# A change to a kernel

A Trainium2 kernel in raw Bass. Each change is traced through the code before it is run; then its result is given, and at the end why.

## The inputs

From the reference program:

~~~python
D_MODEL = 1024
BATCH = 1
SEQ = 1024
DEPTH = 1
DEC_BATCH = 8
DEC_SEQ = 16
PAST_LEN = 512
CHUNK = 64
N_META = 16
CONV_WIDTH = 3
CONV_DIM = D_MODEL
SB_HEADS = 8
SB_HEAD_DIM = D_MODEL // SB_HEADS
SB_DIM = SB_HEADS * SB_HEAD_DIM
Q_BLOCK = 128
EPS = 1e-6
SPLITS = (CONV_DIM, CONV_DIM, CONV_DIM, CONV_DIM, SB_DIM, SB_DIM, SB_DIM, SB_DIM, D_MODEL, D_MODEL)
IN_DIM = sum(SPLITS)
SPLIT_OFFSETS = [int(o) for o in np.cumsum(SPLITS)[:-1]]
kernel_name = "gated_conv_stickbreak_hybrid_step"
_drawn_inputs = setup_inputs
def setup_inputs(seed: int = 0) -> dict:
    key = jax.random.key(seed)
    ks = jax.random.split(key, 16)
    nrm = jax.random.normal
    f32 = jnp.float32
    return {
        "x_prompt": nrm(ks[0], (BATCH, SEQ, D_MODEL), f32),
        "x_sample": nrm(ks[1], (DEC_BATCH, DEC_SEQ, D_MODEL), f32),
        "cache_k": nrm(ks[2], (DEPTH, DEC_BATCH, PAST_LEN, SB_HEADS, SB_HEAD_DIM), f32),
        "cache_v": nrm(ks[3], (DEPTH, DEC_BATCH, PAST_LEN, SB_HEADS, SB_HEAD_DIM), f32),
        "state_conv": nrm(ks[4], (DEPTH, DEC_BATCH, CONV_WIDTH - 1, CONV_DIM), f32),
        "meta_tokens": nrm(ks[5], (N_META, D_MODEL), f32),
        "norm_g": 1.0 + 0.01 * nrm(ks[6], (DEPTH, D_MODEL), f32),
        "w_in": nrm(ks[7], (DEPTH, D_MODEL, IN_DIM), f32) * D_MODEL ** -0.5,
        "b_in": 0.01 * nrm(ks[8], (DEPTH, IN_DIM), f32),
        "q_norm_g": 1.0 + 0.01 * nrm(ks[9], (DEPTH, SB_HEAD_DIM), f32),
        "k_norm_g": 1.0 + 0.01 * nrm(ks[10], (DEPTH, SB_HEAD_DIM), f32),
        "conv_w": nrm(ks[11], (DEPTH, CONV_WIDTH, CONV_DIM), f32) * CONV_WIDTH ** -0.5,
        "w_conv_o": nrm(ks[12], (DEPTH, CONV_DIM, D_MODEL), f32) * CONV_DIM ** -0.5,
        "w_sb_o": nrm(ks[13], (DEPTH, SB_DIM, D_MODEL), f32) * SB_DIM ** -0.5,
        "w_o": nrm(ks[14], (DEPTH, D_MODEL, D_MODEL), f32) * D_MODEL ** -0.5,
    }
def setup_inputs(seed=0):
    import zlib
    import numpy as np
    out = dict(_drawn_inputs(seed))
    spreads = {}
    factors = {'norm_g': 3.89,
     'b_in': 4.118,
     'q_norm_g': 64.0,
     'k_norm_g': 24.748,
     'cache_k': 8.0,
     'cache_v': 8.0,
     'state_conv': 3.353}
    for name, (base, spread) in spreads.items():
        noise = np.random.default_rng([zlib.crc32(name.encode()), seed]).standard_normal(out[name].shape)
        drawn = base * np.exp(spread * noise) if base else spread * noise
        out[name] = __import__('jax').numpy.asarray(drawn.astype(out[name].dtype))
    for name, factor in factors.items():
        out[name] = (out[name] * factor).astype(out[name].dtype)
    return out
~~~

## The kernel

This version passes the check below. Parts that the changes do not touch are left out, as marked.

~~~python
from collections import namedtuple
from contextlib import ExitStack
import concourse.bass as bass
from concourse import mybir
F32 = mybir.dt.float32
F32R = mybir.dt.float32r
BF16 = mybir.dt.bfloat16
ALU = mybir.AluOpType
ACT = mybir.ActivationFunctionType
P = 128
D = 1024
KC = D // P
META, SEQ, NB, DS, PAST = 16, 1024, 8, 16, 512
HEADS, HD = 8, 128
PT = SEQ // P
SAMPLE0 = META + SEQ
TOK = SAMPLE0 + NB * DS
LIVE = TOK - META
TILES = PT + 2
# ... lines 20 to 33 left out
def split_product(pe, out, left, right, ks=range(KC)):
    (lh, ll), (rh, rl) = left, right
    for k in ks:
        pe.matmul(out, lh(k), rh(k), start=k == 0, stop=False)
        pe.matmul(out, lh(k), rl(k), start=False, stop=False)
        mm = pe.matmul(out, ll(k), rh(k), start=False, stop=k == KC - 1)
    return mm
class Group:
    pass
Programs = namedtuple("Programs", "sync gpsimd tensor scalar vector")
class Core:
    def __init__(self, nc, ctx):
        self.nc, self.ctx = nc, ctx
    def sem(self, name):
        return self.ctx.enter_context(self.nc.semaphore(name))
    def sb(self, ctx, name, shape, dt=F32):
        return ctx.enter_context(self.nc.sbuf_tensor(name, shape, dt))
HELD = {}
def hold(eng, sem, value):
    eng.wait_ge(sem, value)
    eng.sem_inc(HELD["waits_held"], 1)
class WeightTiles:
    def __init__(self, c, ctx, name, slots, per_round, after=None, rounds=0):
# ... lines 57 to 71 left out
    def start_pool(self, pool):
        pool.sem_inc(self.lo_ok, self.slots)
    def load(self, sp, i, j, src):
        s = j % self.slots
        sp.wait_ge(self.lo_ok, self.count(i, j) + 1)
        sp.dma_start(self.raw[:, s, :, :], src).then_inc(self.raw_in[s], 16)
# ... lines 78 to 82 left out
    def split_lo(self, pool, i, j):
        s = j % self.slots
        pool.wait_ge(self.hi_ok, self.count(i, j) + 1)
        pool.tensor_tensor(self.lo[:, s, :, :], self.raw[:, s, :, :], self.hi[:, s, :, :].bitcast(F32),
                           ALU.subtract).then_inc(self.lo_ok, 1)
    def ready(self, pe, i, j):
        pe.wait_ge(self.lo_ok, self.count(i, j) + 1 + self.slots)
    def product(self, pe, j, out, right, ks=range(KC)):
        s = j % self.slots
        return split_product(pe, out, (lambda k: self.hi[:, s, k, :], lambda k: self.lo[:, s, k, :]), right, ks)
def x_moving(c, c0, c1):
    return (lambda k: c.xh[:, k, c0:c1], lambda k: c.xl[:, k, c0:c1])
NORM_ORDER = [META_TILE] + list(range(PT + 1))
CHUNK_TILES = [4, 7, 10]
def front(c, d):
# ... lines 98 to 100 left out
    with ExitStack() as ctx:
# ... lines 102 to 105 left out
        last = c.sb(ctx, "last_u", [P, KC, 2 + NB * 2])
# ... lines 107 to 145 left out
    yh_ok = c.sem("yh_ok")
    yl_ok = c.sem("yl_ok")
# ... lines 148 to 171 left out
    def sync(sp, load_qkv, first_loads):
# ... lines 173 to 198 left out
        def two_blocks(i, more):
            for b in range(2):
# ... lines 201 to 204 left out
                if b and not more:
                    sp.wait_ge(yl_ok, 3 * KC)
# ... lines 207 to 265 left out
    def tensor(pe):
        def turn(p):
            n = rows[p]
            pe.wait_ge(normed, p + 1)
            for j in range(2):
                if p:
                    pe.wait_ge(lo_ok, 2 * (p - 1) + j + 1)
                for k in range(4):
                    mm = pe.transpose(c.bank_t[j][:, k * P:k * P + n],
                                      xn[0:n, p % 3, (4 * j + k) * P:(4 * j + k + 1) * P], c.ident[0:n, 0:n])
                mm.then_inc(turned, 1)
        def conv_chunk(i, j, n):
# ... lines 278 to 285 left out
            w.product(pe, j, banks[q % 2][:, 0:c1 - c0], x_moving(c, c0, c1)).then_inc(full, 1)
        pe.wait_ge(made, 3)
        for p in range(TILES):
            turn(p)
            if p == 4:
# ... lines 291 to 294 left out
                for k in range(KC):
                    mm = pe.transpose(c.bank_o[:, 128 + 16 * k:144 + 16 * k], st16[:, k * P:(k + 1) * P],
                                      c.ident[0:16, 0:16])
                mm.then_inc(small_turned, 1)
# ... lines 299 to 314 left out
        for k in range(KC):
            mm = pe.transpose(c.bank_z[0:18, k * P:(k + 1) * P], last[:, k, :], c.ident[:, :])
        mm.then_inc(last_turned, 1)
        def two_blocks(i, first):
            for j in range(6):
                b = 2 * i + j // 3
                wg.ready(pe, i, j)
                for n, (c0, c1) in enumerate(CHL):
# ... lines 323 to 326 left out
                    elif j % 3 == 1:
                        if first and j == 1 and n == 0:
                            pe.wait_ge(yl_ok, 3 * KC)
# ... lines 330 to 334 left out
                    wg.product(pe, j, g_banks[n][:, 0:c1 - c0], right).then_inc(g_full, 1)
# ... lines 336 to 338 left out
    def scalar(act, first_splits):
# ... lines 340 to 363 left out
        def one_conv(i, more):
            def rest_of_y(n):
                c0, c1 = CHL[n]
                hold(act, y_ok, 3 * i + n + 1)
                act.activation(row(yh, i, c0 - META, c1 - META),
                               yt[:, c0 - META:c1 - META], ACT.Copy).then_inc(yh_ok, 1)
# ... lines 370 to 420 left out
        act.wait_ge(yl_ok, 3 * KC)
# ... lines 422 to 424 left out
    def vector(dve):
# ... lines 426 to 433 left out
        def lo(p):
            n, (c0, c1) = rows[p], tile_cols(NORM_ORDER[p])
            for j in range(2):
                dve.wait_ge(hi_ok, 2 * p + j + 1)
                dve.tensor_tensor(c.xl[:, 4 * j:4 * j + 4, c0:c1],
                                  c.bank_t[j][:, :].rearrange("p (k n) -> p k n", k=4)[:, :, 0:n],
                                  c.xh[:, 4 * j:4 * j + 4, c0:c1].bitcast(F32), ALU.subtract).then_inc(lo_ok, 1)
# ... lines 441 to 456 left out
        with dve.Fori(0, KC) as i:
            dve.tensor_copy(us[:, :, 0:2], state[:, bass.ds(i, 1), :].rearrange("p o (b j) -> p (o b) j", j=2)
                            ).then_inc(u_ok, 1)
            for n, (c0, c1) in enumerate(CH):
# ... lines 461 to 464 left out
                mm = dve.scalar_tensor_tensor(out=up[:, c0:e], in0=banks[q % 2][:, 0:e - c0], scalar=bias("h", i),
                                              in1=cs[:, c0:e], op0=ALU.add, op1=ALU.mult)
                if n < 2:
                    mm.then_inc(d_out, 1)
            mm.then_inc(u_ok, 1)
# ... lines 470 to 476 left out
            for r in range(3):
# ... lines 478 to 482 left out
                for dst, src in pairs:
                    if r == 0:
                        dve.tensor_scalar(dst, src, wr, None, ALU.mult).then_inc(tap_ok, 1)
# ... lines 486 to 499 left out
            for n, (c0, c1) in enumerate(CHL):
# ... lines 501 to 507 left out
                dve.wait_ge(yh_ok, 3 * i + n + 1)
                dve.tensor_tensor(row(yl, i, a, b), yt[:, a:b],
                                  row(yh, i, a, b).bitcast(F32), ALU.subtract).then_inc(yl_ok, 1)
        dve.wait_ge(last_turned, 1)
        dve.tensor_copy(last_rows[:, 0:512], c.bank_z[0:18, 0:512]).then_inc(last_out, 1)
        dve.tensor_copy(last_rows[:, 512:1024], c.bank_z[0:18, 512:1024]).then_inc(last_out, 1)
        with dve.Fori(0, KC) as i:
            dve.wait_ge(m_stored, 16 * i + 16)
            for n, (c0, c1) in enumerate(CHL):
                dve.wait_ge(g_full, 9 * i + 3 + n + 1)
                dve.wait_ge(g_ok, 3 * i + n + 1)
                dve.tensor_tensor(outs[:, 0, c0 - META:c1 - META], g_banks[n][:, 0:c1 - c0],
                                  gate[:, c0 - META:c1 - META], ALU.mult).then_inc(m_ok, 1)
    def y_c_used(eng):
        eng.wait_ge(g_full, 9 * (KC - 1) + 6)
    def bank_read(eng, n):
        eng.wait_ge(s_ok, 3 * (KC - 1) + n + 1 + 3)
    def all_stored(eng):
        eng.wait_ge(stored, 32)
        eng.wait_ge(m_stored, 16 * (KC + 1))
        eng.wait_ge(s_stored, 16 * (KC + 1))
    done = Group()
    done.y_c_used, done.bank_read, done.stored = y_c_used, bank_read, all_stored
    return Programs(sync, gpsimd, tensor, scalar, vector), done
ORDER = [7, 6, 5, 4, "samples", 3, 2, 1, 0]
UNITS = len(ORDER)
# ... lines 534 to 542 stand in the diff
    items = ["meta"] + list(range(ORDER[u] + 1))
    return [items[i:i + 4] for i in range(0, len(items), 4)]
def prompt_units_before(u):
    return u - (u > SAMPLE_UNIT)
def groups_before(u):
# ... lines 548 to 554 stand in the diff
    elif slot < UNITS + 1:
        groups = [("a", slot - 1, g) for g in range(len(value_groups(slot - 1)))]
        before += groups[:2]
        if slot <= 3:
            after += [("k", 2 * slot)] + groups[2:] + [("k", 2 * slot + 1)]
        if slot > SAMPLE_UNIT and slot < UNITS:
            after += [("v", 2 * (slot - SAMPLE_UNIT - 1)), ("v", 2 * (slot - SAMPLE_UNIT - 1) + 1)]
        if slot >= 2 and nxt:
            after.append(("x", slot - 2))
        if slot == UNITS and nxt:
            after += [("x", TILES - 2), ("x", TILES - 1)]
    return before, after
def turn_plan(nxt):
# ... lines 568 to 574 stand in the diff
    cache_v = d["cache_v"][0].rearrange("b (n p) h d -> b p n h d", p=P)
    plans = {True: turn_plan(True), False: turn_plan(False)}
    wz, w3, w3h, w3l, bias3, gain, qk, v = buf.wz, buf.w3, buf.w3h, buf.w3l, buf.bias3, buf.gain, buf.qk, buf.v
    qkn, junk, ss, ms, rs, half = buf.qkn, buf.junk, buf.ss, buf.ms, buf.rs, buf.half
    beta, keep, at, ats, kc, vc, kt = buf.beta, buf.keep, buf.at, buf.ats, buf.kc, buf.vc, buf.kt
    qbd, ot, zs = buf.qbd, buf.ot, buf.zs
    y_again = w3[:, :, :].rearrange("p k e -> p (k e)")
# ... lines 582 to 584 left out
    proj_ok, proj_out = c.sem("proj_bank_full"), c.sem("proj_bank_out")
# ... lines 586 to 590 left out
    score_ok, kq_ok = c.sem("scores_ok"), c.sem("cache_scores_ok")
    keep_ok, beta_ok = c.sem("keep_ok"), c.sem("beta_ok")
# ... lines 593 to 596 left out
    qbd_ok = c.sem("q_block_ok")
    zsig_ok = c.sem("z_sig_ok")
# ... lines 599 to 604 stand in the diff
        n = plan[key]
        return FIRST_T + NT * h + n, c.bank_t[n % 2]
    def proj_bank(h, par, n):
        return FIRST_P + NPROJ * h + n, c.bank_p[(FIRST_P + par + n) % 2]
    def z_bank(h, par, n):
        if n:
            return proj_bank(h, par, n - 1)
        return FIRST_P + NPROJ * h - 1, c.bank_p[(FIRST_P + par - 1) % 2]
    def head_block(name, h):
        return bass.ds(h + OFF[name] // P, 1)
    def all_heads(eng, head):
# ... lines 616 to 628 left out
    def load_z(sp, h):
        sp.dma_start(wz.raw[:, 0, :, :], w_cols[:, :, head_block("z_s", h), :]).then_inc(wz.raw_in[0], 16)
    def first_loads(sp):
        load_bias(sp, 0, 0)
        sp.dma_start(gain[:, 0, :], d["q_norm_g"].to_broadcast([P, P])).then_inc(gain_in, 16)
        sp.dma_start(gain[:, 1, :], d["k_norm_g"].to_broadcast([P, P])).then_inc(gain_in, 16)
        load_z(sp, 0)
# ... lines 636 to 640 left out
    def first_splits(act):
        split_qkv_hi(act, 0)
    def sync(sp):
# ... lines 644 to 661 left out
        def head(h, par, pairs, nxt, nxt2):
# ... lines 663 to 667 left out
            for slot in range(UNITS):
# ... lines 669 to 675 left out
                if slot == 1 and nxt2:
                    sp.wait_ge(wz.lo_ok, h + 2 + 1)
                    load_z(sp, h + 2)
                if slot and not nxt and slot < UNITS - 1:
                    k = slot - 1
                    if k == 0:
                        sp.wait_ge(w3_lo, 4 * HEADS)
                        sp.wait_ge(y_stored, 16 * HEADS)
# ... lines 684 to 689 stand in the diff
                if slot and nxt:
                    store(h + 1, 1 - par, slot - 1)
            if nxt:
# ... lines 693 to 706 left out
        sp.wait_ge(wz.lo_ok, 1 + 1)
        load_z(sp, 1)
        for t in range(TILES):
            store(0, 0, t)
        all_heads(sp, head)
# ... lines 712 to 718 stand in the diff
            a = 1 if t == META_TILE else 0
            hold(pool, sq_ok, TILES * h + t + 1)
# ... lines 721 to 723 left out
        def split_qkv_lo(h):
            for j in range(4):
                k = slice(2 * j, 2 * j + 2)
                pool.wait_ge(w3_hi, 4 * h + j + 1)
                pool.tensor_tensor(w3l[:, k, :], w3[:, k, :], w3h[:, k, :].bitcast(F32),
                                   ALU.subtract).then_inc(w3_lo, 1)
        def head(h, par, pairs, nxt, nxt2):
            pool.wait_ge(t_out, FIRST_T + NT * h + 1)
            hold(pool, kq_ok, NB * h + 2)
            pool.tensor_copy(qbd[:, :].rearrange("p (b w) -> p b w", w=P + DS)[:, :, 0:DS],
                             qk[:, par, 0, SAMPLE0:TOK].rearrange("p (b j) -> p b j", j=DS)).then_inc(qbd_ok, 1)
            if nxt:
                split_qkv_lo(h + 1)
                rstd(h + 1, 0)
# ... lines 738 to 743 stand in the diff
        pool.memset(qbd[:, :], 0.0).then_inc(half_ok, 1)
        pool.wait_ge(half_ok, 2)
        split_qkv_lo(0)
        wz.split_lo(pool, 0, 0)
# ... lines 748 to 750 left out
    def tensor(pe):
        def project(h, t, number):
            n, (c0, c1) = rows_of(t), tile_cols(t)
            a = P if t == META_TILE else 0
            num, bank = number
            pe.wait_ge(proj_out, num + 1)
            for j in range(4):
                if t == 0:
                    pe.wait_ge(w3_lo, 4 * h + j + 1)
                mm = split_product(pe, bank[0:n, a:3 * P], (lambda k: c.xh[:, k, c0:c1], lambda k: c.xl[:, k, c0:c1]),
                                   (lambda k: w3h[:, k, a:3 * P], lambda k: w3l[:, k, a:3 * P]), (2 * j, 2 * j + 1))
            mm.then_inc(proj_ok, 1)
        def turn_rows(h, t, number):
            n = rows_of(t)
            num, bank = number
# ... lines 766 to 768 left out
            else:
                pe.wait_ge(t_out, num + 1)
                pe.transpose(bank[:, 0:P], qkn[0:n, t % 2, 0:P], c.ident[0:n, 0:n])
            pe.transpose(bank[:, P:P + n], qkn[0:n, t % 2, P:2 * P], c.ident[0:n, 0:n]).then_inc(t_full, 1)
        def silu_gate(h, n, number, between=None):
            c0, c1 = CHL[n]
            num, bank = number
# ... lines 776 to 785 stand in the diff
                pe.matmul(c.bank_z[:, 0:P], qk[:, par, 0, SAMPLE0:TOK], qk[:, par, 1, SAMPLE0:TOK],
                          start=True, stop=False)
                pe.matmul(c.bank_z[:, 0:P], c.identb[:, :], c.mask_s[:, :], start=False, stop=True).then_inc(score_ok, 1)
# ... lines 789 to 799 stand in the diff
        def turn_cache(h, par, plan, b):
            num, bank = turn_bank(h, plan, ("k", b))
            pe.wait_ge(k_in[b % 2], 16 * (NB // 2 * h + b // 2 + 1))
            pe.wait_ge(t_out, num + 1)
            for n in range(PAST // P):
                mm = pe.transpose(bank[:, n * P:(n + 1) * P], kc[:, b % 2, n, :], c.ident[:, :])
            mm.then_inc(t_full, 1)
# ... lines 807 to 812 left out
        def turn_a(h, par, plan, u, g):
            slot = (par + u) % 2
            num, bank = turn_bank(h, plan, ("a", u, g))
            if g == 0:
                pe.wait_ge(a_ok, UNITS * h + u + 1)
            pe.wait_ge(t_out, num + 1)
            for m, item in enumerate(value_groups(u)[g]):
                if item == "meta":
                    src, n = beta[:, slot, 0:META], META
                elif item == "new":
                    src, n = beta[:, slot, PAST:PAST + P], P
                else:
                    a = item * P + (0 if u == SAMPLE_UNIT else META)
                    src, n = beta[:, slot, a:a + P], P
                mm = pe.transpose(bank[0:n, m * P:(m + 1) * P], src, c.ident[:, :])
            mm.then_inc(t_full, 1)
        def weigh(h, par, plan, u, g):
# ... lines 830 to 833 left out
            for m, item in enumerate(groups[g]):
                t = META_TILE if item == "meta" else item
                n = rows_of(t)
                mm = pe.matmul(c.bank_o[:, 0:P], v[0:n, par, t, :], at[0:n, gg % 2, m * P:(m + 1) * P],
                               start=g == 0 and m == 0, stop=g == len(groups) - 1 and m == len(groups[g]) - 1)
            mm.then_inc(pv_ok, 1)
        def cache_values(h, par, plan, b):
            num, bank = turn_bank(h, plan, ("v", b))
            pe.wait_ge(t_out, num + 1)
            pe.wait_ge(t_out, turn_bank(h, plan, ("a", SAMPLE_UNIT, 1))[0] + 1 + 2)
# ... lines 844 to 846 left out
            for n in range(PAST // P):
                mm = pe.matmul(bank[:, 0:DS], vc[:, b % 2, n, :], ats[:, n * P + b * DS:n * P + (b + 1) * DS],
                               start=False, stop=n == PAST // P - 1)
            mm.then_inc(t_full, 1)
        def head(h, par, pairs, nxt, nxt2):
            plan = plans[nxt]
            pe.wait_ge(t_out, FIRST_T + NT * h + 2)
# ... lines 854 to 906 left out
    def scalar(act):
        def squares(h, t):
            n, s = rows_of(t), t % 2
            act.wait_ge(rows_ok, TILES * h + t + 1)
            for j in range(1 if t == META_TILE else 0, 2):
                mm = act.activation(junk[0:n, j, :], qkn[0:n, s, j * P:(j + 1) * P], ACT.Square,
                                    accum_out=ss[0:n, s, j:j + 1])
            mm.then_inc(sq_ok, 1)
        def copy_rows(q, t, number):
            n, (c0, c1) = rows_of(t), tile_cols(t)
            num, bank = number
            act.wait_ge(t_full, num + 1)
            if t == META_TILE:
                act.activation(qk[:, q, 1, c0:c1], bank[:, P:P + n], ACT.Copy).then_inc(t_out, 1)
# ... lines 921 to 923 left out
        def sigmoids(slot, parts, first, second):
            for m, (dst, scale, sem) in enumerate([(keep, -SCALE, first), (beta, SCALE, second)]):
                for n, (a, e, z) in enumerate(parts):
                    mm = act.activation(dst[:, slot, a:e], z, ACT.Sigmoid, scale=scale)
                if sem is not None:
                    mm.then_inc(sem, 1)
        def betas(h, par, u, plan):
            slot, w = (par + u) % 2, width(u)
            act.wait_ge(score_ok, UNITS * h + u + 1)
            if u == SAMPLE_UNIT:
# ... lines 934 to 939 stand in the diff
            sigmoids(slot, [(META, w, c.bank_z[:, 0:w - META])], keep_ok, beta_ok)
        def copy_cache_k(h, plan, b):
            num, bank = turn_bank(h, plan, ("k", b))
            act.wait_ge(t_full, num + 1)
            act.wait_ge(kq_ok, NB * h + b + 1)
            act.activation(kt[:, b % 2, :], bank[:, :], ACT.Copy).then_inc(t_out, 1)
        def copy_a(h, plan, u, g):
            items, gg = value_groups(u)[g], groups_before(u) + g
            num, bank = turn_bank(h, plan, ("a", u, g))
            act.wait_ge(t_full, num + 1)
            if u == SAMPLE_UNIT:
                a, n = (PAST, P) if items == ["new"] else (0, PAST)
                act.activation(ats[:, a:a + n], bank[:, 0:n], ACT.Copy).then_inc(t_out, 1)
                return
            act.wait_ge(pv_ok, NGROUPS * h + gg + 1)
# ... lines 955 to 958 left out
            act.activation(at[:, gg % 2, a:len(items) * P], bank[:, a:len(items) * P], ACT.Copy).then_inc(t_out, 1)
        def copy_o(h, plan, b):
            num, bank = turn_bank(h, plan, ("v", b))
            act.wait_ge(t_full, num + 1)
            act.activation(ot[:, SEQ + b * DS:SEQ + (b + 1) * DS], bank[:, 0:DS], ACT.Copy).then_inc(t_out, 1)
        def z_sigmoid(h, n, number):
            c0, c1 = CHL[n]
            num, bank = number
# ... lines 967 to 969 left out
        def split_y_hi(k, src):
            act.activation(c.xh[:, k, 0:LIVE], src, ACT.Copy).then_inc(yh_ok, 1)
        def head(h, par, pairs, nxt, nxt2):
# ... lines 973 to 985 left out
            if nxt:
# ... lines 987 to 989 left out
            for slot in range(1, UNITS + 1):
                before, after = slot_steps(slot, nxt)
                if slot < UNITS:
# ... lines 993 to 1000 stand in the diff
                if nxt:
                    squares(h + 1, slot - 1)
                if slot == 1 and nxt:
                    wz.split_hi(act, h + 1, 0)
                if not nxt and slot < UNITS - 1:
                    k = slot - 1
                    act.wait_ge(y_in[k % 2], 16 * (k // 2 + 1))
                    split_y_hi(k, y_again[:, (k % 2) * LIVE:(k % 2 + 1) * LIVE])
            if nxt:
# ... lines 1010 to 1014 left out
            else:
                for n, (a, e) in enumerate(LIVE_CHUNKS):
                    act.wait_ge(y_ok, HEADS + n)
                    act.activation(c.xh[:, HEADS - 1, a:e], ot[:, a:e], ACT.Copy).then_inc(yh_ok, 1)
        act.sem_inc(t_out, 2)
        act.sem_inc(beta_ok, 1)
# ... lines 1021 to 1030 left out
    def vector(dve):
        def rows(h, q, pairs, t, number):
            n, s = rows_of(t), t % 2
            a = P if t == META_TILE else 0
            num, bank = number
            dve.wait_ge(proj_ok, num + 1)
# ... lines 1037 to 1044 left out
        def normalise(h, t):
            n, s = rows_of(t), t % 2
            dve.wait_ge(rstd_ok, TILES * h + t + 1)
            for j in range(1 if t == META_TILE else 0, 2):
                mm = dve.scalar_tensor_tensor(out=qkn[0:n, s, j * P:(j + 1) * P], in0=qkn[0:n, s, j * P:(j + 1) * P],
                                              scalar=rs[0:n, s, j:j + 1], in1=gain[0:n, j, :],
                                              op0=ALU.mult, op1=ALU.mult)
            mm.then_inc(norm_ok, 1)
        def sticks(h, par, u):
            slot, w, n = (par + u) % 2, width(u), UNITS * h + u
            dve.wait_ge(keep_ok, n + 1)
# ... lines 1056 to 1059 left out
            dve.wait_ge(beta_ok, n + 1 + 1)
            dve.tensor_tensor(beta[:, slot, 0:w - 1], beta[:, slot, 0:w - 1], keep[:, slot, 1:w],
                              ALU.mult).then_inc(a_ok, 1)
        def take_o(h, u):
            if u == SAMPLE_UNIT:
# ... lines 1065 to 1067 left out
            a = ORDER[u] * P
            dve.wait_ge(pv_ok, NGROUPS * h + groups_before(u + 1) + 2)
            dve.tensor_copy(ot[:, a:a + P], c.bank_o[:, 0:P]).then_inc(o_out, 1)
        def z_silu(h, n, number):
            c0, c1 = CHL[n]
            z = zs[:, c0 - META:c1 - META]
            dve.wait_ge(zsig_ok, 3 * h + n + 1)
# ... lines 1075 to 1083 stand in the diff
            for n in (1, 2):
                z_silu(h, n, z_bank(h, par, n))
            for slot in range(1, UNITS + 1):
                if slot < UNITS:
                    sticks(h, par, slot)
                if nxt:
                    rows(h + 1, 1 - par, pairs + par, slot - 1, proj_bank(h, par, 2 + slot - 1))
# ... lines 1091 to 1099 stand in the diff
                dve.tensor_tensor(ot[:, a:e], zs[:, a:e], ot[:, a:e], ALU.mult).then_inc(y_ok, 1)
            if nxt:
                rows(h + 1, 1 - par, pairs + par, TILES - 1, proj_bank(h, par, 2 + TILES - 1))
                normalise(h + 1, TILES - 1)
                z_silu(h + 1, 0, proj_bank(h, par, 2 + TILES))
            else:
# ... lines 1106 to 1112 stand in the diff
        for t in range(TILES):
            rows(0, 0, 0, t, (t, c.bank_p[t % 2]))
            normalise(0, t)
# ... lines 1116 to 1122 stand in the diff
    heads.load_qkv, heads.first_loads, heads.first_splits = load_qkv, first_loads, first_splits
    heads.raw_y_split, heads.y_split = raw_y_split, y_split
    return Programs(sync, gpsimd, tensor, scalar, vector), heads
def merge_and_output(c, d, e):
    so_cols = d["w_sb_o"][0].rearrange("(k p) (n e) -> p k n e", p=P, e=P)
    o_cols = d["w_o"][0].rearrange("(k p) (n e) -> p k n e", p=P, e=P)
    x_tiles = d["x_prompt"][0].rearrange("(t p) (n e) -> p t n e", p=P, e=P)
# ... lines 1130 to 1133 left out
    ROUNDS = KC // 2
    w, mh, ml, sg, m1, xt, yt, yo = e.w, e.mh, e.ml, e.sg, e.m1, e.xt, e.yt, e.yo
    wo = w.continued(ROUNDS, 2)
# ... lines 1137 to 1146 left out
    stored = [c.sem(f"y_stored{s}") for s in range(2)]
    so_banks = [c.bank_p[0], c.bank_p[1], c.bank_o, c.bank_z[:, 0:512], c.bank_z[:, 512:1024], c.bank_s[:, :]]
# ... lines 1149 to 1154 stand in the diff
            sp.dma_start(sg[:, s, :], d["sgate"][n].rearrange("o p n -> (o p) n")).then_inc(g_in[s], 16)
            sp.dma_start(m1[:, s, :], d["m1"][n].rearrange("o p n -> (o p) n")).then_inc(m_in[s], 16)
        def load_x(i, s):
# ... lines 1158 to 1165 stand in the diff
        with sp.Fori(0, ROUNDS - 1) as i:
            for s in range(2):
                w.load(sp, i + 1, s, so_cols[:, :, bass.ds(2 * i + 2 + s, 1), :])
                sp.wait_ge(ml_ok, 6 * i + 3 * s + 3)
                load_parts(i + 1, s)
        for s in range(2):
            sp.sem_inc(stored[s], 32)
            wo.load(sp, 0, s, o_cols[:, :, s, :])
            if s == 0:
                sp.wait_ge(ml_ok, 1)
            load_x(0, s)
        def one_pair(i, more):
            for s in range(2):
                n = bass.ds(2 * i + s, 1)
                if more:
                    wo.load(sp, i + 1, s, o_cols[:, :, bass.ds(2 * i + 2 + s, 1), :])
                sp.wait_ge(added, 6 * i + 3 * s + 3 + 6)
                sp.dma_start(y_tiles[:, :, n, :].rearrange("p t o e -> p t (o e)"), yo[:, s, 0:PT, :]).then_inc(stored[s], 16)
                sp.dma_start(ys_rows[:, n, :].rearrange("p o e -> p (o e)"), yo[:, s, PT, :]).then_inc(stored[s], 16)
                if more:
                    load_x(i + 1, s)
        with sp.Fori(0, ROUNDS - 1) as i:
            one_pair(i, True)
        one_pair(ROUNDS - 1, False)
# ... lines 1190 to 1197 stand in the diff
        w.split_hi(act, 0, 0)
        w.split_hi(act, 0, 1)
# ... lines 1200 to 1224 left out
    def vector(dve):
        dve.sem_inc(gated, 6)
        with dve.Fori(0, ROUNDS) as i:
            for s in range(2):
                def low(n):
                    a, b = chunks[n]
                    dve.wait_ge(mh_ok, 6 * i + 3 * s + n + 1)
                    dve.tensor_tensor(row(ml, 2 * i + s, a, b), m1[:, s, a:b],
                                      row(mh, 2 * i + s, a, b).bitcast(F32), ALU.subtract).then_inc(ml_ok, 1)
# ... lines 1234 to 1244 left out
        with dve.Fori(0, ROUNDS) as i:
            for s in range(2):
                dve.wait_ge(x_in[s], 32 * i + 32)
                dve.wait_ge(stored[s], 32 * i + 32)
                for g, (a, b) in enumerate(groups):
                    dve.wait_ge(turned, 6 * i + 3 * s + g + 1)
                    dve.tensor_tensor(yo[:, s, a:b, :], turn_banks[g][:, 0:(b - a) * P].rearrange("p (t e) -> p t e", e=P),
                                      xt[:, s, a:b, :], ALU.add).then_inc(added, 1)
    def tensor(pe, y_split):
        def merge_pair(i, first):
            for s in range(2):
                w.ready(pe, i, s)
                for n, (a, b) in enumerate(chunks):
                    out, y = so_banks[3 * s + n][:, 0:b - a], x_moving(c, a, b)
                    pe.wait_ge(gated, 6 * i + 3 * s + n + 1)
                    if first and s == 0:
                        w.product(pe, s, out, y, range(KC - 1))
                        y_split(pe, n)
                        mm = w.product(pe, s, out, y, range(KC - 1, KC))
                    else:
                        mm = w.product(pe, s, out, y)
                    mm.then_inc(so_full, 1)
        merge_pair(0, True)
        with pe.Fori(1, ROUNDS) as i:
            merge_pair(i, False)
        def product(i, s, first=False):
            wo.ready(pe, i, s)
            for n, (a, b) in enumerate(chunks):
                if first:
                    pe.wait_ge(ml_ok, 6 * (ROUNDS - 1) + 3 + n + 1)
                else:
                    pe.wait_ge(copied, 6 * i + 3 * s + n + 1 - 3)
                wo.product(pe, s, o_banks[n][:, 0:b - a],
                           (lambda k: mh[:, k, a:b], lambda k: ml[:, k, a:b])).then_inc(full, 1)
        def turn(i, s):
            for g, (a, b) in enumerate(groups):
                pe.wait_ge(copied, 6 * i + 3 * s + (2, 3, 3)[g])
                pe.wait_ge(added, 6 * i + 3 * s + g + 1 + 3)
                for t in range(a, b):
                    mm = pe.transpose(turn_banks[g][:, (t - a) * P:(t - a + 1) * P], yt[:, s, t * P:(t + 1) * P],
                                      c.ident[:, :])
                mm.then_inc(turned, 1)
        product(0, 0, first=True)
        with pe.Fori(0, ROUNDS - 1) as i:
            product(i, 1)
            turn(i, 0)
            product(i + 1, 0)
            turn(i, 1)
# ... lines 1293 to 1299 stand in the diff
        e.mh = c.sb(low, "m_hi", [P, KC, LIVE], F32R)
        with ExitStack() as parts:
            e.sg = c.sb(parts, "gate_s", [P, 2, LIVE])
            e.m1 = c.sb(parts, "m_part", [P, 2, LIVE])
        e.yt = c.sb(low, "y_turned", [P, 2, LIVE])
# ... lines 1305 to 1336 left out
def build(nc, d):
# ... lines 1338 to 1340 left out
    with ExitStack() as ctx:
        c = Core(nc, ctx)
        HELD["waits_held"] = c.sem("waits_held")
        c.bank_z = ctx.enter_context(nc.psum_tensor("bank_z", [P, 2 * 512], F32))
        c.bank_s = ctx.enter_context(nc.psum_tensor("bank_s", [P, 512], F32))
        c.bank_p = [ctx.enter_context(nc.psum_tensor(f"bank_p{i}", [P, 512], F32)) for i in range(2)]
        c.bank_t = [ctx.enter_context(nc.psum_tensor(f"bank_t{i}", [P, 512], F32)) for i in range(2)]
        c.bank_o = ctx.enter_context(nc.psum_tensor("bank_o", [P, 512], F32))
        c.ident, c.identb = c.sb(ctx, "ident", [P, P]), c.sb(ctx, "ident_bf16", [P, P], BF16)
        c.mask, c.mask_s = c.sb(ctx, "mask", [P, P], BF16), c.sb(ctx, "mask_samples", [P, P], BF16)
        c.bias = c.sb(ctx, "bias_turned", [P, 80])
        c.xh = c.sb(ctx, "x_hi", [P, KC, TOK], F32R)
# ... lines 1353 to 1360 stand in the diff
                first.sync(sp, heads.load_qkv, heads.first_loads)
                middle.sync(sp)
                last.sync(sp, heads.raw_y_split)
            @block.gpsimd
            def _(pool):
                first.gpsimd(pool)
                middle.gpsimd(pool)
                last.gpsimd(pool)
            @block.tensor
            def _(pe):
                first.tensor(pe)
                middle.tensor(pe)
                last.tensor(pe, heads.y_split)
            @block.scalar
            def _(act):
                first.scalar(act, heads.first_splits)
                middle.scalar(act)
                last.scalar(act)
            @block.vector
            def _(dve):
                first.vector(dve)
                middle.vector(dve)
                last.vector(dve)
INPUTS = ["x_prompt", "x_sample", "cache_k", "cache_v", "state_conv", "meta_tokens", "norm_g", "w_in", "b_in",
          "q_norm_g", "k_norm_g", "conv_w", "w_conv_o", "w_sb_o", "w_o"]
OUTPUTS = [("y_prompt", (1, SEQ, D)), ("y_sample", (NB, DS, D)), ("k_prompt", (1, 1, SAMPLE0, HEADS, HD)),
           ("v_prompt", (1, 1, SAMPLE0, HEADS, HD)), ("conv_prompt", (1, 1, 2, D)),
# ... lines 1388 to 1403 left out
~~~

## The check

Each version is built for the chip and then run in the instruction-level simulator with its race detector on. The run must end, and the outputs must be finite and agree with the reference within bounds. A version can fail by a data race, a semaphore race, a deadlock, NaN or inf, wrong values, a read of memory that it has not written, or a refusal by the build. The simulator fills memory that was never written with NaN and refuses most reads of bytes that still belong to an earlier tile.

## Change 1, to the kernel above

~~~diff
--- before.py
+++ after.py
@@ -534,9 +534,11 @@
 SAMPLE_UNIT = ORDER.index("samples")
 PROMPT_UNITS = UNITS - 1
 FIRST_P, NPROJ = TILES + 1, TILES + 3
-FIRST_T, NT, NGROUPS = TILES, 50, 14
+FIRST_T, NT, NGROUPS = TILES, 44, 14
 def width(u):
     return PAST + P if u == SAMPLE_UNIT else META + P * (ORDER[u] + 1)
+def meta_apart(u):
+    return u != SAMPLE_UNIT and (P * (ORDER[u] + 1)) % 512 == 0
 def value_groups(u):
     if u == SAMPLE_UNIT:
         return [["new"], [0, 1, 2, 3]]
@@ -548,7 +550,7 @@
     return sum(len(value_groups(v)) for v in range(u) if v != SAMPLE_UNIT)
 def slot_steps(slot, nxt):
     before, after = [], []
-    if slot < UNITS and slot != SAMPLE_UNIT:
+    if slot < UNITS and meta_apart(slot):
         before.append(("m", slot))
     if slot == 0:
         before += [("k", 0), ("k", 1)]
@@ -568,7 +570,7 @@
     order = [step for slot in range(UNITS + 1) for part in slot_steps(slot, nxt) for step in part]
     assert not nxt or len(order) == NT
     return {key: n for n, key in enumerate(order)}
-def attention(c, d, buf, front_stored, split_next):
+def attention(c, d, buf, front_stored, following):
     w_cols = d["w_in"][0].rearrange("(k p) (n e) -> p k n e", p=P, e=P)
     b_cols = d["b_in"].rearrange("o (n e) -> o n e", e=P)
     cache_k = d["cache_k"][0].rearrange("b (n p) h d -> b p n h d", p=P)
@@ -599,6 +601,7 @@
     y_ok, y_stored = c.sem("y_s_ok"), c.sem("y_s_stored")
     y_in = [c.sem(f"y_s_in{s}") for s in range(2)]
     yh_ok, yl_ok = c.sem("y_s_hi_ok"), c.sem("y_s_lo_ok")
+    y_last_ok = c.sem("last_y_s_lo_ok")
     def rows_of(t):
         return META if t == META_TILE else P
     def turn_bank(h, plan, key):
@@ -684,6 +687,9 @@
                     if k >= 2:
                         sp.wait_ge(yl_ok, k - 1)
                     sp.dma_start(y_again[:, (k % 2) * LIVE:(k % 2 + 1) * LIVE], d["ys"][k]).then_inc(y_in[k % 2], 16)
+                if slot == UNITS - 3 and not nxt:
+                    sp.wait_ge(proj_ok, FIRST_P + NPROJ * (HEADS - 1))
+                    following.first_loads(sp)
                 if slot > SAMPLE_UNIT:
                     for b in range(2):
                         next_cache("v", load_v, 2 * (slot - SAMPLE_UNIT - 1) + b)
@@ -712,7 +718,6 @@
         for s in range(2):
             sp.wait_ge(k_stored[s], 16 * (HEADS * TILES // 2 + 1))
             sp.wait_ge(v_stored[s], 16 * (HEADS * TILES // 2 + 1))
-        sp.wait_ge(proj_ok, FIRST_P + NPROJ * (HEADS - 1))
     def gpsimd(pool):
         def rstd(h, t):
             n, s = rows_of(t), t % 2
@@ -738,6 +743,15 @@
                 wz.split_lo(pool, h + 1, 0)
                 for t in range(1, TILES):
                     rstd(h + 1, t)
+            else:
+                following.weights.start_pool(pool)
+                for k in range(HEADS - 1):
+                    pool.wait_ge(yh_ok, k + 1)
+                    pool.tensor_tensor(c.xl[:, k, 0:LIVE], y_again[:, (k % 2) * LIVE:(k % 2 + 1) * LIVE],
+                                       c.xh[:, k, 0:LIVE].bitcast(F32), ALU.subtract).then_inc(yl_ok, 1)
+                    if k == HEADS - 3:
+                        following.weights.split_lo(pool, 0, 0)
+                following.weights.split_lo(pool, 0, 1)
         wz.start_pool(pool)
         front_stored.y_c_used(pool)
         pool.memset(half[:, :], -0.5).then_inc(half_ok, 1)
@@ -776,10 +790,10 @@
             if n == 0:
                 wz.ready(pe, h, 0)
             pe.wait_ge(proj_out, num + 1)
-            wz.product(pe, 0, bank[:, 0:c1 - c0], x_moving(c, c0, c1), range(KC // 2))
+            wz.product(pe, 0, bank[:, 0:c1 - c0], x_moving(c, c0, c1), range(KC - 2))
             if between:
                 between()
-            wz.product(pe, 0, bank[:, 0:c1 - c0], x_moving(c, c0, c1), range(KC // 2, KC)).then_inc(proj_ok, 1)
+            wz.product(pe, 0, bank[:, 0:c1 - c0], x_moving(c, c0, c1), range(KC - 2, KC)).then_inc(proj_ok, 1)
         def scores(h, par, u, plan):
             pe.wait_ge(beta_ok, UNITS * h + u + 1)
             if u == SAMPLE_UNIT:
@@ -789,11 +803,14 @@
                 return
             b = ORDER[u]
             q = qk[:, par, 0, META + b * P:META + (b + 1) * P]
-            w, diag = P * (b + 1), b * P
+            skip = META if meta_apart(u) else 0
+            w = META + P * (b + 1) - skip
             for a in range(0, w, 512):
                 e = min(a + 512, w)
-                mm = pe.matmul(c.bank_z[:, a:e], q, qk[:, par, 1, META + a:META + e], start=True, stop=e < w)
-            pe.matmul(c.bank_z[:, diag:w], c.identb[:, :], c.mask[:, :], start=False, stop=True).then_inc(score_ok, 1)
+                pe.matmul(c.bank_z[:, a:e], q, qk[:, par, 1, skip + a:skip + e], start=True, stop=e < w)
+            pe.matmul(c.bank_z[:, w - P:w], c.identb[:, :], c.mask[:, :], start=False, stop=True).then_inc(score_ok, 1)
+            if not skip:
+                return
             num, bank = turn_bank(h, plan, ("m", u))
             pe.wait_ge(t_out, num + 1)
             pe.matmul(bank[:, 0:META], q, qk[:, par, 1, 0:META], start=True, stop=True).then_inc(t_full, 1)
@@ -934,6 +951,9 @@
                 act.wait_ge(kq_ok, NB * h + NB + 2)
                 sigmoids(slot, [(0, PAST, c.bank_s[:, :]), (PAST, PAST + P, c.bank_z[:, 0:P])], keep_ok, beta_ok)
                 return
+            if not meta_apart(u):
+                sigmoids(slot, [(0, w, c.bank_z[:, 0:w])], keep_ok, beta_ok)
+                return
             num, bank = turn_bank(h, plan, ("m", u))
             act.wait_ge(t_full, num + 1)
             sigmoids(slot, [(0, META, bank[:, 0:META])], None, t_out)
@@ -993,8 +1013,8 @@
                     betas(h, par, slot, plan)
                 for step in before:
                     turned(step)
-                if slot == UNITS - 1 and not nxt:
-                    split_next(act)
+                if slot == UNITS - 2 and not nxt:
+                    following.first_splits(act)
                 for step in after:
                     if slot < UNITS or step[1] < TILES - 2:
                         turned(step)
@@ -1075,9 +1095,6 @@
             dve.scalar_tensor_tensor(out=z, in0=number[1][:, 0:c1 - c0],
                                      scalar=c.bias[:, head_block("z_s", h)], in1=z,
                                      op0=ALU.add, op1=ALU.mult).then_inc(proj_out, 1)
-        def split_y_lo(k, src):
-            dve.wait_ge(yh_ok, k + 1)
-            dve.tensor_tensor(c.xl[:, k, 0:LIVE], src, c.xh[:, k, 0:LIVE].bitcast(F32), ALU.subtract).then_inc(yl_ok, 1)
         def head(h, par, pairs, nxt, nxt2):
             plan = plans[nxt]
             sticks(h, par, 0)
@@ -1091,9 +1108,6 @@
                 take_o(h, slot - 1)
                 if nxt:
                     normalise(h + 1, slot - 1)
-                elif slot < UNITS - 1:
-                    k = slot - 1
-                    split_y_lo(k, y_again[:, (k % 2) * LIVE:(k % 2 + 1) * LIVE])
             dve.wait_ge(o_out, PROMPT_UNITS * h + PROMPT_UNITS + 1)
             dve.wait_ge(t_out, turn_bank(h, plan, ("v", NB - 1))[0] + 1 + 2)
             for a, e in [(0, LIVE)] if nxt else LIVE_CHUNKS:
@@ -1106,7 +1120,7 @@
                 for n, (a, e) in enumerate(LIVE_CHUNKS):
                     dve.wait_ge(yh_ok, HEADS + n)
                     dve.tensor_tensor(c.xl[:, HEADS - 1, a:e], ot[:, a:e], c.xh[:, HEADS - 1, a:e].bitcast(F32),
-                                      ALU.subtract).then_inc(yl_ok, 1)
+                                      ALU.subtract).then_inc(y_last_ok, 1)
         dve.sem_inc(proj_out, 2)
         dve.sem_inc(o_out, 1)
         dve.wait_ge(gain_in, 32)
@@ -1116,7 +1130,8 @@
         z_silu(0, 0, (TILES, c.bank_p[TILES % 2]))
         all_heads(dve, head)
     def y_split(pe, n):
-        pe.wait_ge(yl_ok, HEADS + n)
+        pe.wait_ge(yl_ok, HEADS - 1)
+        pe.wait_ge(y_last_ok, n + 1)
     def raw_y_split(sp):
         sp.wait_ge(yl_ok, HEADS - 1)
     heads = Group()
@@ -1149,6 +1164,9 @@
     o_banks = [c.bank_p[0], c.bank_p[1], c.bank_o]
     turn_banks = [c.bank_t[0], c.bank_t[1], c.bank_z[:, 0:512]]
     chunks = LIVE_CHUNKS
+    def first_loads(sp):
+        for s in range(2):
+            w.load(sp, 0, s, so_cols[:, :, s, :])
     def sync(sp, parts_free):
         def load_parts(i, s):
             n = bass.ds(2 * i + s, 1)
@@ -1158,8 +1176,6 @@
             n = bass.ds(2 * i + s, 1)
             sp.dma_start(xt[:, s, 0:PT, :], x_tiles[:, :, n, :].rearrange("p t o e -> p t (o e)")).then_inc(x_in[s], 16)
             sp.dma_start(xt[:, s, PT, :], xs_rows[:, n, :].rearrange("p o e -> p (o e)")).then_inc(x_in[s], 16)
-        for s in range(2):
-            w.load(sp, 0, s, so_cols[:, :, s, :])
         parts_free(sp)
         for s in range(2):
             load_parts(0, s)
@@ -1190,8 +1206,7 @@
         for s in range(2):
             sp.wait_ge(stored[s], 32 * (ROUNDS + 1))
     def gpsimd(pool):
-        w.start_pool(pool)
-        with pool.Fori(0, 2 * ROUNDS) as i:
+        with pool.Fori(1, 2 * ROUNDS) as i:
             w.split_lo(pool, i, 0)
             w.split_lo(pool, i, 1)
     def first_splits(act):
@@ -1293,7 +1308,9 @@
         product(ROUNDS - 1, 1)
         turn(ROUNDS - 1, 0)
         turn(ROUNDS - 1, 1)
-    return Programs(sync, gpsimd, tensor, scalar, vector), first_splits
+    first = Group()
+    first.weights, first.first_loads, first.first_splits = w, first_loads, first_splits
+    return Programs(sync, gpsimd, tensor, scalar, vector), first
 def late_buffers(c):
     b, e = Group(), Group()
     with ExitStack() as low:
@@ -1353,8 +1370,8 @@
         c.xl = c.sb(ctx, "x_lo", [P, KC, TOK], F32R)
         first, front_done = front(c, d)
         buf, end = late_buffers(c)
-        last, first_so_splits = merge_and_output(c, d, end)
-        middle, heads = attention(c, d, buf, front_done, first_so_splits)
+        last, first_of_last = merge_and_output(c, d, end)
+        middle, heads = attention(c, d, buf, front_done, first_of_last)
         with nc.Block() as block:
             @block.sync
             def _(sp):
~~~

### Trace

1. Diff in order.
- `NT` 50→44; new `meta_apart`; `("m", slot)` only for such slots.
- `attention` takes `following`; new semaphore `y_last_ok`.
- Sync: `following.first_loads` at slot `UNITS - 3` of the last head, with the `proj_ok` wait moved there from the end.
- Pool, last head: `start_pool`, seven subtractions into `c.xl[:, k, :]` (inc `yl_ok`), `split_lo(0, 0)` and `split_lo(0, 1)`.
- `silu_gate`: split of the k range moves from 4 to 6.
- `scores`: `skip`, one width `w` including the meta columns, in `bank_z`.
- `betas`: one-part sigmoids for non-apart units.
- ACT: `first_splits` at slot 7 instead of 8.
- DVE: `split_y_lo` removed; the last head's low part incs `y_last_ok`.
- `y_split` waits on `yl_ok` and `y_last_ok`.
- Merge: first loads, `start_pool` and round 0 of `split_lo` leave its programs; the Pool loop starts at 1. `build` passes the group.

2. Is `NT` right? `(P * (ORDER[u] + 1)) % 512 == 0` holds for ORDER 7 (1024) and 3 (512) only. Eight "m" steps become two, so 50 − 6 = 44, as the assert demands. `FIRST_T` is 10 and `NT` is even, so `bank_t[n % 2]` keeps alternating across heads. `t_out` starts at 2, and use `num` waits for `num + 1`, which is the copy of use `num - 2`, on the same bank. The last step of a full plan is still `("x", TILES - 1)`.

3. Do the scores stay within banks? ORDER 6: `skip` 0, w = 912, matmuls 0:512 and 512:912, mask at 784:912. ORDER 5: w = 784, mask 656:784. ORDER 4: w = 656, mask 528:656. ORDER 2: w = 400, mask 272:400. ORDER 3: w = 512 without meta, mask 384:512. ORDER 7: mask 896:1024. None crosses 512. The mask matmul has `start=False` and lands on columns that its bank's `start=True` matmul has just set, so it adds. Key columns `w - P` equal META + b·P when `skip` is 0, the diagonal block. The values hold.

4. Is `bank_z` free, and are keep and beta complete? `scores` waits `beta_ok >= UNITS*h+u+1`, with one initial increment, so all earlier betas are finished. The one-part sigmoid writes 0:w of keep and beta and increments `keep_ok` and `beta_ok` once. `sticks` waits on both. Apart units still use `t_out` for the meta piece.

5. Can the moved weight loads deadlock? Pool raises `lo_ok` by 2 early in the last head. Sync slot 6 loads y part 5 after `yl_ok >= 4`, then the two weight tiles. ACT slot 7 runs `first_splits` on those, then `split_y_hi(6)`. Pool after k = 5 waits `hi_ok` for `split_lo(0, 0)`, which ACT slot 7 supplies without needing Pool's k = 6. Sync slot 7 loads part 6 after `yl_ok >= 5`, already given. No cycle appears. Where the weight buffers lie against attention buffers is in left-out lines; the `proj_ok` wait travels with the loads.

6. Are the counts of the later rounds right? Round 0 of `split_lo` runs twice in attention, and `pool.Fori(1, 2 * ROUNDS)` does the rest, so `lo_ok` continues. `w.load(sp, i + 1, s, ...)` still follows the first loads. `yl_ok` totals 7 and `y_last_ok` totals one per chunk, matching `raw_y_split` and `y_split`. `y_again` slot k % 2 is rewritten only after `yl_ok >= k - 1`, so the Pool subtraction and the ACT copy of k − 2 are done.

7. Is the Pool operation legal? `y_again`, `c.xh` and `c.xl` are all SBUF, and Pool already runs the same subtraction form in `split_lo`. PSUM is not touched. The write to `c.xl` follows ACT's `yh_ok`, and ACT's own overwrite of `c.xh` sits at the same place as before, so the last gate's reads are covered by whatever covered that.

8. Which waits went with DVE's `split_y_lo`? The consumer is `merge_pair(0, True)`: for s = 0 it runs `w.product(pe, s, out, y, range(KC - 1))`, reading `c.xl` for k = 0..6, and only then `y_split(pe, n)`, which holds the `yl_ok` wait. So the first product needs order for k = 0..6 from elsewhere.

9. What supplied it before? DVE wrote part 6 at slot 7, then ran `sticks` at slot 8, whose `a_ok` the PE awaits in `turn_a`, and DVE later issues `dve.sem_inc(gated, 6)`. The Trainium skill's PSUM page states that the VectorE queue is strict FIFO, so the later DVE completion covered the earlier write.

10. What supplies it now? PE waits before the first product are `w.ready(pe, 0, 0)` and `gated >= 1`. `ready` asks `lo_ok >= count(0, 0) + 1 + slots`. With count 0 that is 3: two from `start_pool` and one from `split_lo(0, 0)`. Pool issues that one at `if k == HEADS - 3`, that is after k = 5. Each Pool core goes through instructions in turn, so its completion covers k = 0..5.

11. And k = 6? Its subtraction is issued after `split_lo(0, 0)`, and increments `yl_ok` to 7. `split_lo(0, 1)`, after it, is awaited only for s = 1. Does `gated` cover it? DVE raises it after its own program; there DVE waits `yh_ok`, `HEADS + n`, which ACT increments, and nothing from Pool's `yl_ok`. ACT likewise waits on `y_in` and `y_ok`, not `yl_ok`. Sync's `raw_y_split` waits `yl_ok`, but the first product waits for no load that Sync issues after that wait. So at chunk 0 the PE reads `c.xl[:, 6, a:b]` with nothing printed ordering it after Pool's write of those bytes. Chunk 1 is safe, since `y_split(pe, 0)` has run by then.

12. Could timing hide it? Pool's k = 6 runs around ACT slot 7, and the PE gets to the merge after slots 8 and 9, so the values would likely be right. The check runs a race detector, which asks for an order and not for luck. PE lines 854 to 906 are left out; a wait there on `yl_ok` would close this, and the old code needed none.

13. Weighing: the counts, score widths and waits of the first half hold. The one fault met is the unordered Pool write and TensorE read of `c.xl` part 6 in the first merge product, present on every schedule. The forecast is a data race; the remaining doubt lies in the left-out PE lines and in buffer placement, where an unordered overlap would also be a race.

Verdict before the run: it fails with a data race (chance of passing: 14 in 100).

### Result

The version failed with a data race.

~~~text
RaceCondition: Single-core race (core 0)
READ(x_lo) without proper synchronization with prior op WRITE(x_lo) which is Pool instruction #309, but this READ is only synchronized with Pool instructions through #308.
Prior Instruction I-1608 :  PL TensorTensor wait:S[y_s_hi_ok]>=7 out=[dt.float32r@x_lo_set+7008:[[9344, 128], [1, 1152]]] in=[dt.float32@wqkv_raw_set:[[3072, 128], [1, 1152]], dt.float32@x_hi_set+7008:[[9344, 128], [1, 1152]]] op=AluOpType.subtract  update:S[y_s_lo_ok]++1
Current Instruction I-6523 :  PE Matmult out=[dt.float32@bank_p0_set:[[512, 128], [1, 384]]] in=[dt.float32r@x_lo_set+7008:[[9344, 128], [1, 384]], dt.float32r@wm_hi_set+768:[[2048, 128], [1, 128]]] start_tensor_calc=False stop_tensor_calc=False tile_size=(128, 128) tile_position=(0, 0) 
~~~

## Trying a fix

Step 11 found it. Offset 7008 is 6 * 1168, so both sides name part 6 of `x_lo`; Pool #309 is its subtraction and #308 is `split_lo(0, 0)`. TensorE needs `yl_ok` at 7 before its first merge product; `raw_y_split` supplies exactly that wait.

~~~diff
--- before.py
+++ after.py
@@ -1388,4 +1388,5 @@
                 first.tensor(pe)
                 middle.tensor(pe)
+                heads.raw_y_split(pe)
                 last.tensor(pe, heads.y_split)
             @block.scalar
~~~

Pool raises `yl_ok` seven times, so reaching 7 means all seven subtractions have finished before any merge product reads `c.xl`. Pool's last one needs ACT's seventh `yh_ok`, and nothing from the merge, so no cycle arises. No count or buffer changes. The last part keeps `y_last_ok`. The remaining risk is a later conflict that the first stop hid, likely in merge buffers laid over attention buffers by left-out lines. Chance of passing: 82 in 100.

The patched version passed the check.

The run confirms that one wait ahead of `last.tensor` closes the race and that nothing it hid fails the check; the patched version was not run on a chip. The patch cures the fault. It gives up one overlap: parts 0 to 5 of the first product now also wait for part 6. The `yl_ok` wait left in `y_split` is then redundant.

## Why change 1 failed

The deciding rule is from the Trainium skill's overview: engines run in parallel and synchronise only through semaphores. A wait placed after a read gives that read no order.

The late wait also stands in the passing kernel. There DVE wrote part 6 at slot 7 and afterwards ran `sticks` for unit 8, whose `a_ok` PE awaits in `turn_a`. Moving the writer to Pool removed that cover.

A chip could read stale bytes too (not run).

The trace in hindsight. The forecast was right. Steps 8 to 11 decided it, and they hold.

Step 10's value of 3 rests on `count` and `slots`, whose lines are left out; "through #308" fits it. Step 12's likely-right values are a guess that no run shows. The result settles its doubt about PE lines 854 to 906: no wait there covered part 6. The first run reported no race from a buffer overlap before this one, and the patched version, with the same loads, met none.

To carry over. When work moves from one engine to another, look for every reader that has no wait of its own for that work before its read, whether the wait comes later or is missing, and check whether it was ordered only by a later semaphore of the old engine. Then see which increment of the new engine that reader awaits, itself or through another engine, and which of the new engine's writes come after that increment.
